# A change to a kernel

A Trainium2 kernel in Tile. Each change is traced through the code before it is run; then its result is given, and at the end why.

## The inputs

From the reference program:

~~~python
D_MODEL = 2048
BATCH = 1
SEQ = 512
DEPTH = 1
DEC_BATCH = 8
DEC_SEQ = 1
PAST_LEN = 4096
PAGE_SIZE = 128
MIX_WIDTH = D_MODEL
DN_WIDTH = MIX_WIDTH // 2
DN_HEADS = 8
DN_HEAD_DIM = DN_WIDTH // DN_HEADS
CONV_W = 4
CHUNK = 64
POOL_WIDTH = MIX_WIDTH - DN_WIDTH
POOL_WINDOWS = (2, 4, 8, 16)
N_POOL_GROUPS = len(POOL_WINDOWS)
POOL_GROUP = POOL_WIDTH // N_POOL_GROUPS
POOL_BUF = max(POOL_WINDOWS) - 1
D_FF = -(-8 * D_MODEL // (3 * 256)) * 256
IN_COLS = 4 * DN_WIDTH + 2 * DN_HEADS + POOL_WIDTH
EPS = 1e-6
kernel_name = "hymba_gdn_pool_decoder_step"
_drawn_inputs = setup_inputs
def setup_inputs(seed: int = 0) -> dict:
    key = jax.random.key(seed)
    ks = jax.random.split(key, 20)
    f32 = jnp.float32
    def nrm(k, shape, scale):
        return jax.random.normal(k, shape, f32) * scale
    x_prompt = nrm(ks[0], (BATCH, SEQ, D_MODEL), 1.0)
    x_sample = nrm(ks[1], (DEC_BATCH, DEC_SEQ, D_MODEL), 1.0)
    state_delta = nrm(ks[2], (DEPTH, DEC_BATCH, DN_HEADS, DN_HEAD_DIM, DN_HEAD_DIM), DN_HEAD_DIM ** -0.5)
    state_conv = nrm(ks[3], (DEPTH, DEC_BATCH, CONV_W - 1, 3 * DN_WIDTH), 1.0)
    state_pool = nrm(ks[4], (DEPTH, DEC_BATCH, POOL_BUF, POOL_WIDTH), 1.0)
    norm_mix = 1.0 + nrm(ks[5], (DEPTH, D_MODEL), 0.02)
    w_in = nrm(ks[6], (DEPTH, D_MODEL, IN_COLS), D_MODEL ** -0.5)
    conv_w = nrm(ks[7], (DEPTH, CONV_W, 3 * DN_WIDTH), CONV_W ** -0.5)
    a_log = jnp.log(jax.random.uniform(ks[8], (DEPTH, DN_HEADS), f32, 1.0, 16.0))
    dt = jnp.exp(jax.random.uniform(ks[9], (DEPTH, DN_HEADS), f32, math.log(1e-3), math.log(1e-1)))
    dt_bias = dt + jnp.log(-jnp.expm1(-dt))
    dn_norm = 1.0 + nrm(ks[10], (DEPTH, DN_HEAD_DIM), 0.02)
    w_pool = nrm(ks[11], (DEPTH, N_POOL_GROUPS, POOL_GROUP, POOL_GROUP), POOL_GROUP ** -0.5)
    pool_scale = 1.0 + nrm(ks[12], (DEPTH, POOL_WIDTH), 0.1)
    w_out = nrm(ks[13], (DEPTH, MIX_WIDTH, D_MODEL), (2 * DEPTH * MIX_WIDTH) ** -0.5)
    norm_ffn = 1.0 + nrm(ks[14], (DEPTH, D_MODEL), 0.02)
    w_gate_up = nrm(ks[15], (DEPTH, D_MODEL, 2 * D_FF), D_MODEL ** -0.5)
    w_down = nrm(ks[16], (DEPTH, D_FF, D_MODEL), (2 * DEPTH * D_FF) ** -0.5)
    norm_final = 1.0 + nrm(ks[17], (D_MODEL,), 0.02)
    return {"x_prompt": x_prompt, "x_sample": x_sample,
            "state_delta": state_delta, "state_conv": state_conv, "state_pool": state_pool,
            "norm_mix": norm_mix, "w_in": w_in, "conv_w": conv_w, "a_log": a_log,
            "dt_bias": dt_bias, "dn_norm": dn_norm, "w_pool": w_pool, "pool_scale": pool_scale,
            "w_out": w_out, "norm_ffn": norm_ffn, "w_gate_up": w_gate_up, "w_down": w_down,
            "norm_final": norm_final}
def setup_inputs(seed=0):
    import zlib
    import numpy as np
    out = dict(_drawn_inputs(seed))
    spreads = {}
    factors = {'dn_norm': 8.0, 'norm_ffn': 5.457, 'norm_final': 2.816}
    for name, (base, spread) in spreads.items():
        noise = np.random.default_rng([zlib.crc32(name.encode()), seed]).standard_normal(out[name].shape)
        drawn = base * np.exp(spread * noise) if base else spread * noise
        out[name] = __import__('jax').numpy.asarray(drawn.astype(out[name].dtype))
    for name, factor in factors.items():
        out[name] = (out[name] * factor).astype(out[name].dtype)
    return out
~~~

## The kernel

This version passes the check below. Parts that the changes do not touch are left out, as marked.

~~~python
from contextlib import ExitStack
import concourse.bass as bass
import concourse.tile as tile
from concourse import mybir
from concourse._compat import with_exitstack
from concourse.masks import make_identity
F32 = mybir.dt.float32
F32R = mybir.dt.float32r
I32 = mybir.dt.int32
AF = mybir.ActivationFunctionType
ALU = mybir.AluOpType
AX = mybir.AxisListType
PSUM = bass.MemoryType.PSUM
DRAM = bass.MemoryType.DRAM
P = 128
D = 2048
KT = D // P
NB = 8
SEQ = 512
NTOK = NB + SEQ
H = 8
NCH = 4
# ... lines 23 to 26 left out
CHUNKS = ((0, 264), (264, 520))
HALF = NTOK // 2
FP = FT // 2
SIZES = (7, 7, 8)
HG = 8
BUFS = {
    "ext": 2, "y": 1, "ys": 2, "g3": 3, "junk": 1, "ss": 2, "rr": 2, "nb": 1, "u": 1, "tm": 2, "xt_": 1, "uu": 2,
# ... lines 34 to 37 left out
class Weave:
    def __init__(self):
        self.tracks, self.wait, self.now = ([], []), [0, 0], 0
    def add(self, task, track=0, delay=0):
        self.tracks[track].append((task, self.now + delay))
    def step(self):
        self.now += 1
        for i, tasks in enumerate(self.tracks):
            self.wait[i] -= 1
            while tasks and self.wait[i] <= 0 and self.now >= tasks[0][1]:
                n = next(tasks[0][0], None)
                if n is None:
# ... lines 50 to 52 left out
    def finish(self, track):
        while self.tracks[track]:
            self.step()
@with_exitstack
def decoder_kernel(ctx, tc, x_prompt, x_sample, state_delta, state_conv, state_pool, norm_mix, w_in,
# ... lines 58 to 61 left out
    te, act, dve, pool, sp = nc.tensor, nc.scalar, nc.vector, nc.gpsimd, nc.sync
    const = ctx.enter_context(tc.tile_pool(name="const", bufs=1))
    dram = ctx.enter_context(tc.tile_pool(name="dram", bufs=1, space=DRAM))
    ps_mm = ctx.enter_context(tc.tile_pool(name="ps_mm", bufs=3, space=PSUM))
    ps_dn = ctx.enter_context(tc.tile_pool(name="ps_dn", bufs=5, space=PSUM))
    wpl = ctx.enter_context(tc.tile_pool(name="wpl", bufs=3))
    xs_ = ExitStack()
    xpl = xs_.enter_context(tc.tile_pool(name="xpl", bufs=1))
    mpl = ctx.enter_context(tc.tile_pool(name="mpl", bufs=1, side="right"))
    c1s = ExitStack()
    c1 = c1s.enter_context(tc.tile_pool(name="c1", bufs=1, side="right"))
    def pst():
        return ps_dn.tile([P, 512], F32, tag="dn", name="dn")
    ident = const.tile([P, P], F32, name="ident")
    make_identity(nc, ident)
    ones = const.tile([P, P], F32, name="ones")
    pool.memset(ones, 1.0)
    triu = c1.tile([P, P], F32, name="triu")
    pool.affine_select(out=triu, in_=ones, compare_op=ALU.is_ge, fill=0.0, base=0,
                       pattern=[[1, P]], channel_multiplier=-1)
    stril = c1.tile([P, P], F32, name="stril")
    pool.affine_select(out=stril, in_=ones, compare_op=ALU.is_gt, fill=0.0, base=0,
# ... lines 84 to 89 left out
    pool.affine_select(out=striu, in_=ones, compare_op=ALU.is_gt, fill=0.0, base=0,
# ... lines 91 to 93 left out
    for q in range(4):
        r = slice(32 * q, 32 * q + 32)
        pool.tensor_copy(i32[r, :], ident[r, r])
# ... lines 97 to 101 left out
    xh = xpl.tile([P, KT, NTOK], F32R, name="xh")
    xl = xpl.tile([P, KT, NTOK], F32R, name="xl")
    mixa = mpl.tile([P, 8, NTOK], F32, name="mixa")
    mixb = mpl.tile([P, 8, NTOK], F32, name="mixb")
    mix = [mixa[:, k, :] for k in range(8)] + [mixb[:, k, :] for k in range(8)]
    xhk = [xh[:, k, :] for k in range(KT)]
    xlk = [xl[:, k, :] for k in range(KT)]
    xs_d = dram.tile([KT, P, NTOK], F32, name="xs_d")
    h_d = dram.tile([KT, P, NTOK], F32, name="h_d")
    a_d = dram.tile([FP, P, 8, HALF], F32, name="a_d")
    weave = Weave()
    def granule(view, k0, n, mcols, parts=None):
# ... lines 114 to 119 left out
        def cut(eng, r=slice(0, f)):
            if eng is act:
# ... lines 122 to 124 left out
        if parts is None:
# ... lines 126 to 144 left out
    def accumulators():
        return [ps_mm.tile([P, c1 - c0], F32, tag="mm", name="mm") for c0, c1 in CHUNKS]
# ... lines 147 to 172 left out
    def part(hk, half, k0=0, k1=8):
        return (mixa, mixb)[hk][:, k0:k1, HALF * half:HALF * half + HALF]
    def subtract(dst, a, b, eng=dve):
        n = dst.shape[1]
        for r in (slice(0, n // 2), slice(n // 2, n)):
            eng.tensor_tensor(dst[:, r, :], a[:, r, :], b[:, r, :], op=ALU.subtract)
# ... lines 179 to 183 left out
    def pow_mhalf(out, src):
        n = src.shape[0]
        pool.tensor_tensor(out, src, mhalf[:n, :src.shape[1]], op=ALU.pow)
# ... lines 187 to 196 left out
    wba_raw = c1.tile([P, KT, 16], F32, name="wba_raw")
    wba = c1.tile([P, KT, 32], F32R, name="wba")
# ... lines 199 to 211 left out
    pre = pres.enter_context(tc.tile_pool(name="pre", bufs=1))
    ccs = pre.tile([P, NB, 24], F32, name="ccs")
    def columns():
        ext = pre.tile([P, 3 + SEQ], F32, tag="ext", name="ext", bufs=2)
# ... lines 216 to 223 left out
    with tc.tile_pool(name="ph0", bufs=2) as ph0, tc.high_priority(offset=10 * AHEAD), tc.manual_schedule():
        pr0 = ph0.tile([KT, P], F32, name="pr0", bufs=1)
        pr1 = ph0.tile([112, P], F32, name="pr1", bufs=1)
        pr2 = ph0.tile([32, P], F32, name="pr2", bufs=1)
        ss0 = ph0.tile([P, 10], F32, name="ss0", bufs=1)
        rs0 = ph0.tile([P, 8], F32, name="rs0", bufs=1)
        rb = ph0.tile([P, NTOK], F32, name="rb", bufs=1)
        sel = ph0.tile([P, NB], F32, name="sel", bufs=1)
        xts = [ph0.tile([P, D if ti else P], F32, name=f"xt{ti}", bufs=1) for ti in range(5)]
        def span(ti):
            return slice(NB + P * (ti - 1), NB + P * ti) if ti else slice(0, NB)
        def square_sums(ti, eng, cols=slice(0, D), j=0):
            src, out = xts[ti][:, cols], ss0[:, 2 * ti + j:2 * ti + j + 1]
            sq = ph0.tile([P, D // 2 if j else D], mybir.dt.bfloat16, name=f"sq{j}", bufs=1)[:, :src.shape[1]]
            if eng is act:
                act.activation(sq, src, AF.Square, accum_out=out)
            else:
                dve.scalar_tensor_tensor(sq, src, 1.0, src, op0=ALU.mult, op1=ALU.mult, accum_out=out)
        def roots(ti, parts=1):
# ... lines 243 to 246 left out
            pow_mhalf(r, s)
        def diagonal(ti):
            dg = ph0.tile([P, P], F32, name="dg")
            dve.tensor_scalar(dg, ident, rs0[:, ti:ti + 1], None, op0=ALU.mult)
            return dg
        def spread(dg):
            pb = pst()
            te.matmul(pb[:, :P], ones, dg, start=True, stop=True)
# ... lines 255 to 257 left out
        class Block:
# ... lines 259 to 264 left out
            def turn(self):
                self.pt = pt = pst()
                for kk in range(2):
                    for t in range(2):
                        c = 256 * kk + P * t
                        te.transpose(pt[:, c:c + P], xts[1 + 2 * self.ci + t][:, (self.k + kk) * P:(self.k + kk + 1) * P],
                                     ident)
            def fetch(self):
                act.copy(self.raw, self.pt.rearrange("p (k c) -> p k c", k=2))
            def norm(self, n=None):
                if not n:
                    self.xm = ph0.tile([P, 2, 256], F32, name="xm", bufs=4)
                c = slice(0, 256) if n is None else slice(P * n, P * n + P)
                r = slice(self.cols.start + c.start, self.cols.start + c.stop)
                for kk in range(2):
                    dve.scalar_tensor_tensor(self.xm[:, kk, c], self.pt[:, 256 * kk + c.start:256 * kk + c.stop],
                                             nmix(self.k + kk), rb[:, r], op0=ALU.mult, op1=ALU.mult)
# ... lines 282 to 288 left out
        w_first = weights(win_view(1024), KT, parts)
        w_second = weights(win_view(1024 + P), KT // 2, parts)
        raw3 = wpl.tile([P, HG * P], F32, tag="raw", name="raw")
        hi3, lo3 = (ph0.tile([P, HG * P], F32R, name=f"{x}3", bufs=1) for x in ("hi", "lo"))
# ... lines 293 to 309 left out
        sp.dma_start(adt[:, 0:H], a_log[0:1, :].broadcast_to([P, H]))
        sp.dma_start(adt[:, H:2 * H], dt_bias[0:1, :].broadcast_to([P, H]))
        pool.affine_select(out=sel, in_=ones[:, 0:NB], compare_op=ALU.is_ge, fill=0.0, base=0,
                           pattern=[[-KT, NB]], channel_multiplier=1)
        pool.affine_select(out=sel, in_=sel, compare_op=ALU.is_ge, fill=0.0, base=KT - 1,
                           pattern=[[KT, NB]], channel_multiplier=-1)
# ... lines 316 to 318 left out
        half = slice(0, D // 2), slice(D // 2, D)
# ... lines 320 to 322 left out
        def second(ci, j):
            if acc_second[ci] is None:
                acc_second[ci] = ps_mm.tile([P, CHUNKS[ci][1] - CHUNKS[ci][0]], F32, tag="mm", name="mm")
            for k in (2 * j, 2 * j + 1):
                step(acc_second, w_second, xhk, xlk, ci, k)
        def spill(kg):
            m, r = (mixa, mixb)[kg // 2], slice(4 * (kg % 2), 4 * (kg % 2) + 4)
            pool.dma_start(xs_d[4 * kg:4 * kg + 4].rearrange("k p c -> p k c"), m[:, r, :])
# ... lines 331 to 333 left out
        te.transpose(ptp[:, 0:KT], pr0, ident[:KT, :KT])
        pt0 = pst()
        te.transpose(pt0[:, 0:P], xts[0], ident)
        roots(1, 2)
        square_sums(0, act, slice(0, P))
        dve.tensor_copy(prm[:, 96:112], ptp[:, 0:KT])
        sb = ph0.tile([P, P], F32, name="sb", bufs=1)
        dve.tensor_scalar(sb, ones, ss0[:, 0:1], None, op0=ALU.mult)
        pb = pst()
        te.matmul(pb[:, :NB], sb, sel, start=True, stop=True)
        for h in range(2):
            act.copy((mixa, mixb)[h][:, :, 0:NB],
                     pt0[:, 0:P].rearrange("p (b k) -> p k b", k=KT)[:, 8 * h:8 * h + 8, :])
        dve.tensor_scalar(rb[:, 0:NB], pb[:, :NB], 1.0 / D, EPS, op0=ALU.mult, op1=ALU.add)
        pow_mhalf(rb[:, 0:NB], rb[:, 0:NB])
# ... lines 349 to 361 left out
        xms = ph0.tile([P, KT, NB], F32, name="xms", bufs=1)
        for h in range(2):
            r = slice(8 * h, 8 * h + 8)
            dve.tensor_tensor(xms[:, r, :], (mixa, mixb)[h][:, :, 0:NB],
                              prm[:, 96 + 8 * h:104 + 8 * h].rearrange("p (k o) -> p k o", o=1)
                              .broadcast_to([P, 8, NB]), op=ALU.mult)
        on_all(2, pb2)
        B[0].norm(1)
        dve.tensor_tensor(xms, xms, rb[:, 0:NB].rearrange("p (o b) -> p o b", o=1).broadcast_to([P, KT, NB]),
# ... lines 371 to 431 left out
        te.transpose(ptq[:, 0:112], pr1, ident[:112, :112])
# ... lines 433 to 435 left out
        te.transpose(ptq[:, 0:25], pr2[:25, :], ident[:25, :25])
# ... lines 437 to 441 left out
    with ExitStack() as p1:
        p1.enter_context(tc.manual_schedule(engines={mybir.EngineType.PE}))
        gt = p1.enter_context(tc.tile_pool(name="gt", bufs=1))
        d1 = p1.enter_context(tc.tile_pool(name="d1", bufs=1))
        def d1tile(tag, shape, name, dtype=F32):
            return (pre if tag == "ext" else d1).tile(shape, dtype, tag=tag, name=name, bufs=BUFS[tag])
        def scratch(*tags):
            width = {"nb": 1024, "u": 1024}
            tiles = [[d1tile(t, [P, width.get(t, SEQ)], "sc_" + t), 0] for t in tags]
            def take(n):
                for x in tiles:
# ... lines 453 to 463 left out
        def gates():
            take = scratch("aq", "g3")
            bas = d1tile("s0", [32, NTOK], "bas")
            for c0, c1 in CHUNKS:
                pa = pst()[:32, :c1 - c0]
                for k in range(KT):
                    te.matmul(pa, wba[:, k, :], xh[:, k, c0:c1], start=(k == 0), stop=False)
                    te.matmul(pa, wba[:, k, :], xl[:, k, c0:c1], start=False, stop=(k == KT - 1))
# ... lines 472 to 475 left out
            pt = pst()
            for c in range(NCH):
                te.transpose(pt[:, 32 * c:32 * c + 32], bas[:, NB + P * c:NB + P * (c + 1)], ident[:32, :32])
            pt2 = pst()
            te.transpose(pt2[:NB, 0:32], bas[:, 0:NB], ident[:32, :32])
            bt2 = take(160).rearrange("p (c j) -> p c j", c=5)
            dve.memset(bt2[:, 4, :], 0.0)
            dve.tensor_copy(bt2[:, 0:4, :], pt[:, 0:128].rearrange("p (c j) -> p c j", c=4))
# ... lines 484 to 498 left out
            dve.tensor_tensor(ax, bt[:, :, 8:16], db.rearrange("p (o h) -> p o h", o=1).broadcast_to([P, 5, H]),
# ... lines 500 to 513 left out
            dve.scalar_tensor_tensor(gtok, ax, -1.0, al.rearrange("p (o h) -> p o h", o=1).broadcast_to([P, 5, H]),
# ... lines 515 to 520 left out
            te.matmul(pg[:, 64:96], ones, g4, start=True, stop=True)
# ... lines 522 to 537 left out
            dve.tensor_tensor(ds_, es.rearrange("p a (h o) -> p (a h) o", o=1).broadcast_to([NB, 2 * H, NB]),
                              ident[:NB, :NB].rearrange("p (o b) -> p o b", o=1).broadcast_to([NB, 2 * H, NB]),
# ... lines 540 to 542 left out
            te.matmul(pe_[:, 0:128], ones[:NB, :], ds_.rearrange("p a b -> p (a b)"), start=True, stop=True)
# ... lines 544 to 568 left out
        def turned(dst, pieces):
            for r0, tiles in pieces:
                pt = pst()
                n = 0
                for t in tiles:
                    m = t.shape[0]
                    te.transpose(pt[:, n:n + m], t, ident[:m, :m])
                    n += m
                dve.tensor_copy(dst[:, r0:r0 + n], pt[:, :n])
                yield 1
        def states():
# ... lines 580 to 586 left out
            for i in range(3):
                wv = prm[:, i * 24:(i + 1) * 24].rearrange("p (t o) -> p t o", o=1).broadcast_to([P, 24, NB])
                sv = sct[:, :, i, :].rearrange("p b t -> p t b")
                if i == 0:
                    pool.tensor_tensor(scv, sv, wv, op=ALU.mult)
                else:
                    pool.tensor_tensor(tm, sv, wv, op=ALU.mult)
# ... lines 594 to 622 left out
        def bc3(a):
            return a.rearrange("p (c o) -> p c o", o=1).broadcast_to([P, NCH, P])
        def ck(c):
            return slice(P * c, P * (c + 1))
        def qkv_tile(sec, h, out, ext=None):
            t = sec * 8 + h
            if ext is None:
                ext = columns()
                product(weights(win_view(sec * 1024 + h * P), KT), xhk, xlk,
# ... lines 632 to 638 left out
        def decay(h):
            gcb = d1tile("g3", [P, SEQ], "gcb")
            sp.dma_start(gcb, gcr_d[h:h + 1, :].broadcast_to([P, SEQ]))
# ... lines 642 to 647 left out
        def squares(src, ss):
            junk = d1tile("junk", [P, P], "junk")
            for c in range(NCH):
                act.activation(junk, src[:, ck(c)], AF.Square, accum_out=ss[:, c:c + 1])
        def keys(h):
# ... lines 653 to 659 left out
            for c in range(NCH):
                te.transpose(ktp[:, ck(c)], kT[:, ck(c)], ident)
            ss = d1tile("ss", [P, NCH], "ss")
            squares(ktp, ss)
            dve.tensor_scalar(ss, ss, EPS, None, op0=ALU.add)
            rr = d1tile("rr", [P, NCH], "rr")
            pow_mhalf(rr, ss)
# ... lines 667 to 669 left out
            dve.tensor_tensor(ik, ss, rr, op=ALU.mult)
# ... lines 671 to 683 left out
        def eliminate(b):
# ... lines 685 to 691 left out
            for t in range(31, 0, -1):
# ... lines 693 to 695 left out
                dve.tensor_tensor(tv, nb[:, 0:t, t:t + 1].broadcast_to([64, t, w]),
                                  u[:, t:t + 1, t:32].broadcast_to([64, t, w]), op=ALU.mult)
# ... lines 698 to 703 left out
        def delta(h, qT, vT):
# ... lines 705 to 718 left out
            for c in range(NCH):
                te.transpose(qtp[:, ck(c)], qT[:, ck(c)], ident)
            ss = d1tile("ss", [P, NCH], "ss")
            squares(qtp, ss)
            dve.tensor_scalar(ss, ss, EPS, None, op0=ALU.add)
            fq = d1tile("fq", [P, NCH], "fq")
            pow_mhalf(fq, ss)
# ... lines 726 to 729 left out
            for it in range(3):
# ... lines 731 to 744 left out
                if it == 1:
                    vtp = pst()
                    for c in range(NCH):
                        te.transpose(vtp[:, ck(c)], vT[:, ck(c)], ident)
# ... lines 749 to 753 left out
            for c in range(NCH):
                if S is None:
# ... lines 756 to 772 left out
                if S is None:
# ... lines 774 to 777 left out
                te.matmul(op_[:, ck(c)], aq[:, ck(c)], W, start=(S is None), stop=True)
# ... lines 779 to 787 left out
            pow_mhalf(ro, so)
# ... lines 789 to 792 left out
        def gate(h, on):
            otp = pst()
            for c in range(NCH):
                te.transpose(otp[:, ck(c)], on[:, ck(c)], ident)
            yield 1
            dve.scalar_tensor_tensor(mix[h][:, NB:NTOK], otp, dnw, mix[h][:, NB:NTOK], op0=ALU.mult, op1=ALU.mult)
        smp = {}
        def sample_norms():
# ... lines 801 to 803 left out
            dve.tensor_tensor(ys, ccs.rearrange("p b t -> p t b"),
                              prm[:, 72:96].rearrange("p (t o) -> p t o", o=1).broadcast_to([P, 24, NB]), op=ALU.mult)
# ... lines 806 to 809 left out
            kk, qq = kqs[:, :, :, 0], kqs[:, :, :, 1]
            sq = take(192).rearrange("p (a h b) -> p a h b", a=3, h=H)
            pool.tensor_tensor(sq[:, 0], kk, kk, op=ALU.mult)
            pool.tensor_tensor(sq[:, 1], qq, qq, op=ALU.mult)
            pool.tensor_tensor(sq[:, 2], kk, qq, op=ALU.mult)
            yield 8
            pn = pst()
            te.matmul(pn[:, 0:192], ones, sq.rearrange("p a h b -> p (a h b)"), start=True, stop=True)
            nv = take(128)
            dve.tensor_scalar(nv, pn[:, 0:128], EPS, None, op0=ALU.add)
            kqd = take(HB)
            dve.tensor_copy(kqd, pn[:, 128:192])
# ... lines 822 to 824 left out
            dve.tensor_tensor(kns, kk, rn[:, 0:64].rearrange("p (h b) -> p h b", h=H), op=ALU.mult)
# ... lines 826 to 836 left out
        def sample_out():
# ... lines 838 to 856 left out
            te.matmul(po[:, 0:HB], ones, t1, start=True, stop=True)
# ... lines 858 to 864 left out
            te.transpose(pu[:HB, 0:P], us, ident)
# ... lines 866 to 869 left out
        def conv_out():
            for half in range(2):
                pt = pst()
                te.transpose(pt[:96, 0:P], ccs[:, 4 * half:4 * half + 4, :].rearrange("p b t -> p (b t)"), ident)
                st = d1tile("st", [P, P], "st")
                dve.tensor_copy(st[:96, :], pt[:96, 0:P])
# ... lines 876 to 879 left out
            pt = pst()
            te.transpose(pt[:72, 0:P], ccp.rearrange("p j t -> p (j t)"), ident)
            st = d1tile("st", [P, P], "st")
            dve.tensor_copy(st[:72, :], pt[:72, 0:P])
            sp.dma_start(nc_prompt[0, 0].rearrange("j (t p) -> (j t) p", p=P), st[:72, :])
        def z_tile(h):
            w = weights(win_view(3072 + h * P), KT)
            def evict(ci, c0, c1, acc):
                act.activation(mix[h][:, c0:c1], acc, AF.Silu)
            product(w, xhk, xlk, evict)
        wpv = w_pool[0].rearrange("g (k p) c -> p g k c", p=P)
        def pool_tile(t, operands):
            gi = t // 2
            win = 2 << gi
            w = weights(win_view(4112 + t * P), KT)
# ... lines 895 to 906 left out
            while d < win:
# ... lines 908 to 913 left out
            pw = d1tile("s2", [P, NTOK], "pw")
            dve.scalar_tensor_tensor(pw[:, NB:NTOK], cur[:, 15:527], 1.0 / win, pe0[:, 15:527],
# ... lines 916 to 921 left out
        def pool_mix(gi, dh, dl):
            hi, lo = granule(wpv[:, gi], 0, 2, 256)
            yield 1
            for mo in range(2):
                w = [(hi[:, k, mo * P:(mo + 1) * P], lo[:, k, mo * P:(mo + 1) * P]) for k in range(2)]
                m = 8 + 2 * gi + mo
                for ci, (c0, c1) in enumerate(CHUNKS):
# ... lines 929 to 931 left out
                    with tc.high_priority(offset=AHEAD):
                        act.activation(mix[m][:, c0:c1], acc[ci], AF.Copy, scale=pscale(m - 8))
                    yield 1
        def pool_out():
            pt = pst()
            te.transpose(pt[:64, 0:P], pcs.rearrange("p b t -> p (b t)"), ident)
            st = d1tile("st", [P, P], "st")
            dve.tensor_copy(st[:64, :], pt[:64, 0:P])
# ... lines 940 to 942 left out
            pt = pst()
            te.transpose(pt[:120, 0:P], pcp.rearrange("p j t -> p (j t)"), ident)
            st = d1tile("st", [P, P], "st")
            dve.tensor_copy(st[:120, :], pt[:120, 0:P])
# ... lines 947 to 977 left out
        def operands(t):
            gi = t // 2
            if gi not in splits:
                tags = ("ext", "ext") if gi == 3 else (("aq", "vs"), ("qts", "xt_"))[gi % 2]
                dh = [d1tile(x, [P, NTOK], "dh", F32R) for x in tags]
                dl = [d1tile("kd", [P, NTOK], "dl", F32R) for _ in range(2)]
# ... lines 984 to 992 left out
        for k in order[:14]:
            split(xhk[k], xlk[k], mix[k])
        w = weights(w_out[0].rearrange("(k p) c -> p k c", p=P)[:, :, 8 * P:9 * P], KT)
        acc_out = [ps_mm.tile([P, HALF], F32, tag="mm", name="mm") for _ in range(3)]
        def step_out(i, half):
            k = order[i]
            (wh, wl), c = w[k], slice(HALF * half, HALF * half + HALF)
            acc = acc_out[2 if half else k // 8]
            start, stop = i == 0 or not half and i == 8, i == KT - 1 or not half and i == 7
# ... lines 1002 to 1004 left out
        for i in range(KT + SKEW):
            if i == 14:
                weave.finish(1)
                for k in order[14:]:
                    split(xhk[k], xlk[k], mix[k])
            if i < KT:
# ... lines 1011 to 1018 left out
    def stacked(name, bufs=1, side="left"):
        stack = ExitStack()
        return stack, stack.enter_context(tc.tile_pool(name=name, bufs=bufs, side=side, reuse_waits="tile"))
    f12s, f12 = stacked("f12", side="right")
    def form_tiles(pool_, name):
        return tuple(pool_.tile([P, 8, HALF], F32R, name=name + x) for x in "hl")
# ... lines 1025 to 1028 left out
    sqa = p2a.tile([P, NTOK], F32, name="sqa")
    rb2 = p2a.tile([P, NTOK], F32, name="rb2")
    p2s, p2 = stacked("p2", side="right")
    cm = p2.tile([P, 3, HALF], F32, name="cmo")
    wov = w_out[0].rearrange("(k p) c -> p k c", p=P)
    forms = {"B11": (xh[:, 0:8, 0:HALF], xl[:, 0:8, 0:HALF]), "B21": (xh[:, 8:16, 0:HALF], xl[:, 8:16, 0:HALF]),
             "B22": (xh[:, 8:16, HALF:], xl[:, 8:16, HALF:]), "T1": (xh[:, 0:8, HALF:], xl[:, 0:8, HALF:]),
             "T2": b11, "T3": b21, "T4": form_tiles(t4p, "t4o")}
    wgv = w_gate_up[0].rearrange("(k p) c -> p k c", p=P)
    FORM = {"M1": ("A11", "B11"), "M2": ("A12", "B21"), "M3": ("S4", "B22"), "M4": ("A22", "T4"),
            "M5": ("S1", "T1"), "M6": ("S2", "T2"), "M7": ("S3", "T3")}
    FIRST = ("M1", "M2", "M4", "M7", "M6", "M5", "M3")
    LASTLY = ("M1", "M7", "M6", "M5", "M3", "M2", "M4")
    STEADY = ("M1", "M4", "M7", "M6", "M5", "M2", "M3")
    fb = mixb.rearrange("p k c -> p (k c)")
    quarters = mixa[:, 0:4, :].rearrange("p k c -> p (k c)").rearrange("p (q c) -> p q c", q=8)
    rows = [mix[m] for m in (4, 5, 10, 11, 12, 13, 14, 15)]
    def load_raw(src, t=None):
        if t is None:
# ... lines 1048 to 1064 left out
    class Pair:
        def __init__(self, view, out):
            self.view, self.out, self.raw, self.w, self.bank, self.between = view, out, {}, {}, {}, {}
# ... lines 1068 to 1077 left out
        def multiply(self, n):
            self.bank[n] = self.take()
            w, form = FORM[n]
            k0 = 0
            for k, task in self.between.get(n, ()):
                if k > k0:
                    passes(self.bank[n], self.w[w], form, stop=False, ks=range(k0, k))
                task()
                k0 = k
            passes(self.bank[n], self.w[w], form, ks=range(k0, self.w[w][0].shape[1]))
        def take(self):
            return pst()[:, :HALF]
        def combine(self, n):
            m1, u2, u3 = (cm[:, q, :] for q in range(3))
            b = self.bank
            if n == "M1":
                act.copy(m1, b[n])
            elif n == "M6":
                dve.tensor_tensor(u2, m1, b[n], op=ALU.add)
                dve.tensor_tensor(u3, u2, b["M7"], op=ALU.add)
                self.out(1, 0, u3, b["M4"])
# ... lines 1099 to 1101 left out
            elif n == "M2":
# ... lines 1103 to 1105 left out
        def plain(self, hook):
            w = self.w
            a, (b0, *c) = [pst()[:, :HALF] for _ in range(2)], [pst()[:, :HALF] for _ in range(3)]
# ... lines 1109 to 1120 left out
            passes(c[0], w["A12"], "B22", start=False)
            b1 = pst()[:, :HALF]
            passes(b1, w["A22"], "B21")
            hook(3)
            self.out(0, 1, cm[:, 0, :], c[0])
            self.out(1, 0, cm[:, 1, :], b1)
            passes(c[1], w["A22"], "B22", start=False)
            hook(4)
            self.out(1, 1, cm[:, 1, :], c[1])
    class LastPair(Pair):
        def __init__(self, view, to, done):
            super().__init__(view, None)
            self.to, self.done = to, done
        def take(self):
            return ps_mm.tile([P, HALF], F32, tag="mm", name="mm")
        def add(self, name):
            r = self.raw
            a, b, dst, op = {"S3": ("A11", "A21", "A21", ALU.subtract), "S2": ("A22", "S3", "S3", ALU.subtract),
                             "S1": ("S2", "A11", "A11", ALU.add), "S4": ("A12", "S2", "S2", ALU.subtract)}[name]
            r[name] = r[dst]
            dve.tensor_tensor(r[name], r[a], r[b], op=op)
        def combine(self, n):
            m1, u2, u3 = (cm[:, q, :] for q in range(3))
            p = self.bank[n]
            def add(x, a, b=None):
                dve.tensor_tensor(x, a, x if b is None else b, op=ALU.add)
            if n == "M1":
                act.copy(m1, p)
                add(self.to(0, 0), m1)
            elif n == "M7":
                add(u3, p, m1)
            elif n == "M6":
                add(u3, p)
                add(u2, p, m1)
                add(self.to(1, 1), u3)
                add(self.to(1, 0), u3)
            elif n == "M5":
                add(self.to(1, 1), p)
# ... lines 1159 to 1164 stand in the diff
            elif n == "M2":
                add(self.to(0, 0), p)
                self.done(0, 0)
            elif n == "M4":
                add(self.to(1, 0), p)
                self.done(1, 0)
    def strassen(pairs, r21, hook, extra, order=FIRST):
        steps = [(q, n) for q in range(len(pairs)) for n in (order if q == len(pairs) - 1 else STEADY)]
        def block(i):
            return (pairs[steps[i][0]], FORM[steps[i][1]][0]) if i < len(steps) else (None, "")
        for i, (q, n) in enumerate(steps):
            j = i % 7
            hook(q, j)
            if q + 1 < len(pairs):
                swap = q + 2 == len(pairs) and order is FIRST
                name = {0: "A21", 2: "A11", 3: "A12" if swap else "A22", 4: "A22" if swap else "A12"}.get(j)
                if name:
                    pairs[q + 1].load(name, r21 if name == "A21" else None)
            (p, name), (p4, name4) = block(i + 3), block(i + 4)
            pool_ = extra if i % 4 == 0 else wpl
            lastly = isinstance(p4 or p, LastPair)
            if name4 in ("S1", "S2", "S3") and not lastly:
                p4.add(name4)
            if name and (name != "S4" or lastly):
                p.cut(name, pool_)
            if name4 == "S4" or name4[:1] == "S" and lastly:
                p4.add(name4)
            pairs[q].multiply(n)
            pairs[q].combine(n)
            if name == "S4" and not lastly:
                p.cut(name, pool_)
    def gate_out(i, half, a, b):
        c = slice(HALF * half, HALF * half + HALF)
        dve.tensor_tensor(sg[:, i, c], a, b, op=ALU.add)
        act.activation(sg[:, i, c], sg[:, i, c], AF.Silu)
    def up_out(i, half, a, b):
        dve.tensor_tensor(quarters[:, 4 + 2 * i + half, :], a, b, op=ALU.add)
# ... lines 1202 to 1214 left out
    def sample_state(i):
# ... lines 1216 to 1221 left out
        pool.dma_start(ub.rearrange("p b v -> p (b v)"),
                       u_d[r0:r0 + 4, :].rearrange("(o b) v -> o (b v)", o=1).broadcast_to([P, 4 * P]))
        yield
        kv = kns[:, h, bs].rearrange("p (b o) -> p b o", o=1).broadcast_to([P, 4, P])
        eg = sgb[:, 0, h, bs].rearrange("p (b o) -> p b o", o=1).broadcast_to([P, 4, P])
# ... lines 1227 to 1232 left out
    def roots(half):
        pn = pst()
        for j, t0 in enumerate((0, P, HALF - P)):
            te.matmul(pn[:, 2 * j:2 * j + 2], sqa[:, HALF * half + t0:HALF * half + t0 + P], ones[:, 0:2],
                      start=True, stop=True)
        sv = p2a.tile([P, 3], F32, tag="sv", name="sv")
        rv = p2a.tile([P, 3], F32, tag="rv", name="rv")
        dve.tensor_scalar(sv, pn[:, 0:6].rearrange("p (j o) -> p j o", o=2)[:, :, 0], 1.0 / D, EPS,
                          op0=ALU.mult, op1=ALU.add)
        pow_mhalf(rv, sv)
        return rv
    def diagonals(rv):
        dg = p2a.tile([P, HALF], F32, tag="dg", name="dg", bufs=1)
        for j, (t0, n) in enumerate(((0, P), (P, P), (2 * P, HALF - 2 * P))):
            dve.tensor_scalar(dg[:, t0:t0 + n], ident[:, P - n:P], rv[:, j:j + 1], None, op0=ALU.mult)
        return dg
    def spread(half, dg):
        pb = pst()[:, :HALF]
        te.matmul(pb, ones, dg, start=True, stop=True)
        act.copy(rb2[:, HALF * half:HALF * half + HALF], pb)
# ... lines 1253 to 1256 left out
    def normed(hk, half, k0, k1, eng=dve):
        x, rb = part(hk, half, k0, k1), rb2[:, HALF * half:HALF * half + HALF]
        eng.tensor_tensor(x, x, rb.rearrange("p (o c) -> p o c", o=1).broadcast_to([P, k1 - k0, HALF]), op=ALU.mult)
    def mix_t1(k0, k1, eng=dve):
        x = part(0, 0, k0, k1)
        eng.tensor_tensor(x, part(0, 1, k0, k1), x, op=ALU.subtract)
# ... lines 1263 to 1270 left out
    def out_pair(m0):
        def out(i, half, a, b):
            x = mix[m0 + i][:, HALF * half:HALF * half + HALF]
# ... lines 1274 to 1278 left out
    def squares_out(now=False):
        while ready and (now or ready[0][1] + 1 < clock[0]):
            m, _ = ready.pop(0)
            sq = p2.tile([P, NTOK], F32, tag="sq", name="sq")
            act.activation(sq, mix[m], AF.Square)
            pool.dma_start(h_d[m], mix[m])
            (dve if now else pool).tensor_tensor(sqa, sqa, sq, op=ALU.add)
            weigh.append((m, clock[0] + 3))
        while weigh and (now or weigh[0][1] <= clock[0]):
            m, _ = weigh.pop(0)
            act.activation(mix[m], mix[m], AF.Copy, scale=nffn(m))
    PAIRS = (10, 12, 0, 2, 4, 6)
    ops = [out_pair(m) for m in PAIRS]
    last = out_pair(KT - 2)
    r21o = fb[:, 6 * NTOK:6 * NTOK + HG * P]
    xr = p2.tile([P, NTOK], F32, name="xr")
# ... lines 1295 to 1304 left out
    pool.dma_start(mix[9], xs_d[9])
    acc9 = [pst()[:, :HALF] for _ in range(3)]
    def add9(*parts):
        for x, c in parts:
            dve.tensor_tensor(mix[9][:, halves[c]], mix[9][:, halves[c]], acc9[x], op=ALU.add)
# ... lines 1310 to 1313 left out
    for m in (10, 11):
        pool.dma_start(mix[m], xs_d[m])
    ops[0].cut("A22")
    ops[0].add("S3")
    halves = slice(0, HALF), slice(HALF, NTOK)
    for c in halves:
        dve.tensor_tensor(xr[:, c], xr[:, c], acc_out[0], op=ALU.add)
    for half, c in enumerate(halves):
        dve.tensor_tensor(mix[8][:, c], xr[:, c], acc_out[1 + half], op=ALU.add)
    act.activation(sqa, mix[8], AF.Square)
    pool.dma_start(h_d[8], mix[8])
# ... lines 1325 to 1335 left out
    def between(q, j):
        clock[0] += 1
        squares_out()
        if j == 0 and q + 1 < len(ops):
            for m in (PAIRS[q + 1], PAIRS[q + 1] + 1):
                pool.dma_start(mix[m], xs_d[m])
        if q == len(ops) - 1:
            for x in {0: ("+A21",), 2: ("+A11",), 3: ("+A12",), 4: ("+A22",), 5: ("A11",), 6: ("A21",)}.get(j, ()):
                if x[0] == "+":
                    last.load(x[1:], r21o if x == "+A21" else None)
                else:
                    last.cut(x)
            if j == 5:
                gu[0].load("A11")
    strassen(ops, r21o, between, sc0, STEADY)
    for m in (KT - 2, KT - 1):
        pool.dma_start(mix[m], xs_d[m])
    acc_a, acc_b, acc_c = ([pst()[:, :HALF] for _ in range(2)] for _ in range(3))
    w = last.w
    def place(pair, name, hold):
        hi, lo = (hold.rearrange("p k c -> p (k c)")[:, j * HG * P:(j + 1) * HG * P] for j in range(2))
        raw = pair.raw[name]
        act.copy(hi, raw)
        dve.tensor_tensor(lo, raw, hi.bitcast(F32), op=ALU.subtract)
        pair.w[name] = [x.rearrange("p (k c) -> p k c", c=P) for x in (hi, lo)]
# ... lines 1361 to 1377 left out
    def add_to(i, half, acc):
        x = mix[KT - 2 + i][:, HALF * half:HALF * half + HALF]
        dve.tensor_tensor(x, x, acc, op=ALU.add)
    def finish(i, half, acc):
        c = slice(HALF * half, HALF * half + HALF)
        add_to(i, half, acc)
        sq = p2.tile([P, NTOK], F32, tag="sq", name="sq")[:, c]
        act.activation(sq, mix[KT - 2 + i][:, c], AF.Square)
        act.dma_start(h_d[KT - 2 + i][:, c], mix[KT - 2 + i][:, c])
        return sq, c
    def total(sq, c):
        dve.tensor_tensor(sqa[:, c], sqa[:, c], sq, op=ALU.add)
    last.cut("A12")
    gu[0].load("A21")
    passes(acc_a[0], w["A11"], "B11")
    last.cut("A22", sc0)
# ... lines 1394 to 1397 left out
        for half in range(2):
# ... lines 1399 to 1409 left out
    rv = roots(0)
    passes(acc_c[0], w["A11"], "T1", stop=False, ks=range(6, 8))
    passes(acc_c[1], w["A21"], "T1", stop=False, ks=range(5))
    spread(0, diagonals(rv))
# ... lines 1414 to 1429 left out
    cm = cmp_.tile([P, 3, HALF], F32, name="cm")
    sg = cmp_.tile([P, 2, NTOK], F32, name="sg")
# ... lines 1432 to 1436 left out
    def two():
        return [pst()[:, :HALF] for _ in range(2)]
    c0 = [ps_mm.tile([P, HALF], F32, tag="mm", name="mm") for _ in range(2)]
    a0 = two()
    halves = slice(0, HALF), slice(HALF, NTOK)
    w0, w1 = gu[0].w, gu[1].w
    passes(a0[0], w0["A11"], "B11")
    rv = roots(1)
# ... lines 1445 to 1447 left out
    dg = diagonals(rv)
# ... lines 1449 to 1477 left out
    c1 = [ps_mm.tile([P, HALF], F32, tag="mm", name="mm"), pst()[:, :HALF]]
# ... lines 1479 to 1499 left out
    t4h = fl.tile([P, 8, HALF], F32R, name="T4h")
    flls, fll = stacked("fll", side="right")
    forms["T4"] = (t4h, fll.tile([P, 8, HALF], F32R, name="T4l"))
# ... lines 1503 to 1508 left out
    up_out(0, 1, cm[:, 0, :], c1[0])
    gu[2].cut("S3")
    gu[2].add("S2")
    up_out(1, 0, cm[:, 1, :], h1[1])
    up_out(1, 1, cm[:, 1, :], c1[1])
    QUARTER = ("B11", "B12", "B21", "B22", "T1", "T2", "T3", "T4")
    wdq = w_down[0].rearrange("(q j p) c -> p q j c", j=2, p=P)
    stage, spare, staged = [], [], {}
    def fetch(name, part_):
        n = SIZES[part_]
        staged[name] = []
        for r in range(0, n, 2):
            k = min(2, n - r)
            if part_ == 0:
                st = rows[len(spare) % len(rows)]
                spare.append(name)
            else:
                st = stage[-1][1].tile([P, NTOK], F32, tag="st", name="st", bufs=7)
            st = st.rearrange("p (k c) -> p k c", k=2)[:, 0:k, :]
            fp = sum(SIZES[:part_]) + r
            pool.dma_start(st, a_d[fp:fp + k, :, QUARTER.index(name), :].rearrange("k p c -> p k c"))
            staged[name].append((r, st))
    def fill(name, part_):
        if name not in staged:
            fetch(name, part_)
        hi, lo = forms[name]
        for r, st in staged.pop(name):
            k = st.shape[1]
            act.copy(hi[:, r:r + k, :], st)
            dve.tensor_tensor(lo[:, r:r + k, :], st, hi[:, r:r + k, :].bitcast(F32), op=ALU.subtract)
    adding = []
    def squares(now=False):
        if ready and (now or ready[0][3] < clock[0]):
            m, c0, c1, _ = ready.pop(0)
            x = mix[m][:, c0:c1]
            first = m == 2 * ORDER[0]
            sq = sq2 if first else wdp.tile([P, NTOK], F32, tag="sq", name="sq")
            act.activation(sq[:, c0:c1], x, AF.Square)
# ... lines 1547 to 1554 stand in the diff
        q0, q1 = sum(SIZES[:part_]), sum(SIZES[:part_ + 1])
        def view(i, j):
            return wdq[:, q0:q1, j, (2 * mp + i) * P:(2 * mp + i + 1) * P]
        def to(i, half):
            return mix[2 * mp + i][:, HALF * half:HALF * half + HALF]
        def out(i, half, a, b):
            x = to(i, half)
            dve.tensor_tensor(x, x, a, op=ALU.add)
            dve.tensor_tensor(x, x, b, op=ALU.add)
# ... lines 1564 to 1575 stand in the diff
    ORDER = (3, 2, 5, 6, 7, 4, 0, 1)
    dps = [[down_pair(part_, mp) for mp in ORDER] for part_ in range(len(SIZES))]
    r21s = fb[:, 0:HG * P], sg.rearrange("p i c -> p (i c)")[:, 0:HG * P]
    TAIL = {0: ("+A21",), 2: ("+A11",), 3: ("+A12",), 4: ("+A22",), 5: ("A11",), 6: ("A21",)}
    LAST = {0: ("+A11", "+A21", "+A12", "T3"), 1: ("+A22", "B11"), 2: ("A11",), 3: ("T1", "A21"), 4: ("A12", "B21", "<B22")}
    HEAD = {0: ("B22", "+A11", "+A22", "+A21"), 1: ("+A12",), 2: ("A11", "S3", "T2"), 3: ("A22",), 4: ("-S3", "S2")}
    def turn(events, p, r21, part_=0):
        for x in events:
            if x[0] == "+":
                p.load(x[1:], r21 if x == "+A21" else None)
            elif x[0] in "A-":
                p.cut(x.strip("-"))
            elif x[0] == "S":
                p.add(x)
            elif x[0] == "<":
                fetch(x[1:], part_)
            else:
                fill(x, part_)
    def run(pairs, r21, hook=None, order=FIRST, last=None):
        if stage:
            stage.pop()[0].close()
        def during(q, j):
            if hook:
                hook(q, j)
            if last and q == len(pairs) - 1:
                turn(TAIL.get(j, ()), last, r21)
        xcs, xcp = stacked("xc")
        strassen(pairs, r21, during, xcp, order)
        xcs.close()
        stage.append(stacked("st"))
    def cross(part_, last, done=None, then=None):
        r21, r21_ = r21s if part_ == 0 else r21s[1:] * 2
        last.cut("A12")
        fill("T4", part_)
        last.plain(lambda step: turn(LAST[step], dps[part_][0], r21, part_))
        if done:
            done()
        dps[part_][0].plain(lambda step: turn(HEAD[step], dps[part_][1], r21_, part_))
        if then:
            then()
    def hidden(q, j):
        if j == 1 and q % 2 == 0:
            gated(q // 2)
            to_dram(q // 2)
        if q % 2 == 1 and j in (0, 3) and q < 32:
            next(states[q // 2])
# ... lines 1622 to 1668 stand in the diff
    states = [sample_state(i) for i in range(16)]
    run(gu[2:-1], r21s[0], hidden, STEADY, gu[-1])
    sss.close()
    for m in (6, 7):
        pool.dma_start(mix[m], h_d[m])
    cross(0, gu[-1], lambda: gated(FP - 1), lambda: to_dram(FP - 1))
    for mp in ORDER[1:]:
        for m in (2 * mp, 2 * mp + 1):
            pool.dma_start(mix[m], h_d[m])
    for part_ in range(1, len(SIZES)):
        run(dps[part_ - 1][1:-1], r21s[1], None, STEADY, dps[part_ - 1][-1])
        cross(part_, dps[part_ - 1][-1])
# ... lines 1681 to 1698 stand in the diff
    cms.close()
    for x in (wds, flls, f12s):
        x.close()
_INS = ['x_prompt', 'x_sample', 'state_delta', 'state_conv', 'state_pool', 'norm_mix', 'w_in', 'conv_w',
        'a_log', 'dt_bias', 'dn_norm', 'w_pool', 'pool_scale', 'w_out', 'norm_ffn', 'w_gate_up', 'w_down',
        'norm_final']
_OUTS = [((1, 512, 2048), 'float32'), ((8, 1, 2048), 'float32'), ((1, 1, 8, 128, 128), 'float32'),
         ((1, 1, 3, 3072), 'float32'), ((1, 1, 15, 1024), 'float32'), ((1, 8, 8, 128, 128), 'float32'),
         ((1, 8, 3, 3072), 'float32'), ((1, 8, 15, 1024), 'float32')]
def kernel(**inputs):
    import numpy as _np
    import concourse.bacc as _bacc
    import concourse.tile as _tile
    from concourse import mybir as _mybir
    from concourse.bass_utils import run_bass_kernel_spmd as _run
    nc = _bacc.Bacc("TRN2", target_bir_lowering=False, num_devices=1)
    arrays, args = {}, []
    for name in _INS:
        a = _np.ascontiguousarray(inputs[name])
        arrays[f"in_{name}_dram"] = a
        args.append(nc.dram_tensor(f"in_{name}_dram", a.shape, _mybir.dt.from_np(a.dtype), kind="ExternalInput").ap())
    for i, (shape, dtype) in enumerate(_OUTS):
        dt = _mybir.dt.from_np(_np.dtype(dtype))
        args.append(nc.dram_tensor(f"out_{i}_dram", shape, dt, kind="ExternalOutput").ap())
    with _tile.TileContext(nc) as tc:
        decoder_kernel(tc, *args)
    r = _run(nc, [arrays], core_ids=[0])
    return tuple(r.results[0][f"out_{i}_dram"] for i in range(len(_OUTS)))
~~~

## The check

Each version is built for the chip and then run in the instruction-level simulator with its race detector on. The run must end, and the outputs must be finite and agree with the reference within bounds. A version can fail by a data race, a semaphore race, a deadlock, NaN or inf, wrong values, a read of memory that it has not written, or a refusal by the build. The simulator fills memory that was never written with NaN and refuses most reads of bytes that still belong to an earlier tile. Tile gives a tile its slot at its first write; tiles of one tag take their slots in the order in which the code first writes them, while other ready work may be reordered; a deadlock over slots is found when the kernel is built.

## Change 1, to the kernel above

~~~diff
--- before.py
+++ after.py
@@ -1159,6 +1159,7 @@
                 self.done(1, 1)
                 add(u2, p)
                 add(self.to(0, 1), u2)
+                self.done(None, 1)
             elif n == "M3":
                 add(self.to(0, 1), p)
                 self.done(0, 1)
@@ -1547,8 +1548,10 @@
             act.activation(x, x, AF.Copy, scale=nfin(m))
             if not first:
                 adding.append((sq[:, c0:c1], sq2[:, c0:c1]))
-    def add_up(eng=dve):
-        while adding:
+    late = {}
+    def add_up(eng=dve, n=9):
+        while adding and n:
+            n -= 1
             sq, total = adding.pop(0)
             eng.tensor_tensor(total, total, sq, op=ALU.add)
     def down_pair(part_, mp):
@@ -1564,12 +1567,20 @@
             if half and part_ == len(SIZES) - 1:
                 ready.append((2 * mp + i, 0, NTOK, clock[0]))
         def done(i, half):
+            if i is None:
+                add_up(n=1)
+                return
             m, c = 2 * mp + i, slice(HALF * half, HALF * half + HALF)
-            add_up()
-            sq = wdp.tile([P, NTOK], F32, tag="sq", name="sq")[:, c]
+            last = half in late
+            sq = sql[:, c] if last else wdp.tile([P, HALF], F32, tag="sqh", name="sqh")
             act.activation(sq, mix[m][:, c], AF.Square)
             act.activation(mix[m][:, c], mix[m][:, c], AF.Copy, scale=nfin(m))
-            dve.tensor_tensor(sq2[:, c], sq2[:, c], sq, op=ALU.add)
+            if last:
+                if half:
+                    add_up()
+                dve.tensor_tensor(sq2[:, c], sq2[:, c], late[half], op=ALU.add)
+            else:
+                late[half] = sq
         if part_ == len(SIZES) - 1 and mp == ORDER[-1]:
             return LastPair(view, to, done)
         return Pair(view, out)
@@ -1622,47 +1633,63 @@
     rv, fins, smps = {}, [], {}
     def tile_(t):
         return slice(NB + P * t, NB + P * t + P)
-    def token_roots(tiles, samples=False):
+    def token_roots(tiles):
         pn = pst()
-        n = len(tiles) + samples
         for j, t in enumerate(tiles):
-            te.matmul(pn[:, 2 * j:2 * j + 2], sq2[:, tile_(t)], ones[:, 0:2], start=True, stop=True)
-        if samples:
-            ss = smps["ss"] = wdp.tile([P, P], F32, tag="sq", name="sqs")
-            dve.tensor_copy(ss.rearrange("p (b k) -> p b k", b=NB),
-                            sq2[:, 0:NB].rearrange("p (b o) -> p b o", o=1).broadcast_to([P, NB, KT]))
-            te.matmul(pn[:, 2 * n - 2:2 * n], ss, ones[:, 0:2], start=True, stop=True)
-        sv = wdp.tile([P, 3], F32, tag="sv", name="sv", bufs=2)
-        rs = wdp.tile([P, 3], F32, tag="rv", name="rv", bufs=2)
+            c = tile_(t)
+            te.matmul(pn[:, 2 * j:2 * j + 2], sq2[:, c], ones[:, 0:2], start=True, stop=False)
+            te.matmul(pn[:, 2 * j:2 * j + 2], sql[:, c], ones[:, 0:2], start=False, stop=True)
+        finish_roots(pn, tiles)
+    def finish_roots(pn, tiles):
+        n = len(tiles)
+        sv = wdp.tile([P, 2], F32, tag="sv", name="sv", bufs=3)
+        rs = wdp.tile([P, 2], F32, tag="rv", name="rv", bufs=3)
         dve.tensor_scalar(sv[:, :n], pn[:, 0:2 * n].rearrange("p (j o) -> p j o", o=2)[:, :, 0], 1.0 / D, EPS,
                           op0=ALU.mult, op1=ALU.add)
-        for j in range(n):
-            pow_mhalf(rs[:, j:j + 1], sv[:, j:j + 1])
-            rv[tiles[j] if j < len(tiles) else "s"] = rs[:, j:j + 1]
-    def tokens(t, pairs=((2, 3), (1, 0))):
-        for pair in pairs:
+        pow_mhalf(rs[:, :n], sv[:, :n])
+        for j, t in enumerate(tiles):
+            rv[t] = rs[:, j:j + 1]
+    def sample_roots():
+        s8 = wdp.tile([P, NB], F32, name="s8")
+        dve.tensor_tensor(s8, sq2[:, 0:NB], sql[:, 0:NB], op=ALU.add)
+        ss = wdp.tile([P, P], F32, name="sqs")
+        dve.tensor_copy(ss.rearrange("p (b k) -> p b k", b=NB),
+                        s8.rearrange("p (b o) -> p b o", o=1).broadcast_to([P, NB, KT]))
+        pn = pst()
+        te.matmul(pn[:, 0:2], ss, ones[:, 0:2], start=True, stop=True)
+        finish_roots(pn, ("s",))
+    turned_ = {}
+    def turn_tokens(t, kgs, bank=None):
+        for kg in kgs:
+            pt = turned_[t, kg] = (bank or pst)()
+            for kk in range(4):
+                te.transpose(pt[:, kk * P:(kk + 1) * P], mix[4 * kg + kk][:, tile_(t)], ident)
+    def out_tokens(t):
+        for pair in ((2, 3), (1, 0)):
             ot = (fins[0][1] if fins else wpl).tile([P, HG * P], F32, tag="ot" if fins else "raw", name="ot")
             for kg in pair:
-                pt = pst()
-                for kk in range(4):
-                    te.transpose(pt[:, kk * P:(kk + 1) * P], mix[4 * kg + kk][:, tile_(t)], ident)
-                o = ot[:, 512 * (kg % 2):512 * (kg % 2) + 512]
+                o, pt = ot[:, 512 * (kg % 2):512 * (kg % 2) + 512], turned_[t, kg]
                 if kg % 2 == 0:
                     act.activation(o, pt, AF.Copy, scale=rv[t])
                 else:
                     dve.tensor_scalar(o, pt, rv[t], None, op0=ALU.mult)
             sp.dma_start(y_prompt[0][P * t:P * t + P, 512 * min(pair):512 * (max(pair) + 1)], ot)
+    def wide_bank():
+        return ps_mm.tile([P, 512], F32, tag="mm", name="mm")
     def sample_rows():
         xs = fins[0][1].tile([P, P], F32, name="xs", bufs=1)
         for m in range(2):
             dve.tensor_copy(xs.rearrange("p (b k) -> p k b", b=NB)[:, 8 * m:8 * m + 8, :], (mixa, mixb)[m][:, :, 0:NB])
+        return xs
+    def sample_out_rows(xs):
         pt = pst()
         te.transpose(pt[:, 0:P], xs, ident)
         o = fins[0][1].tile([P, P], F32, name="os", bufs=1)
         dve.tensor_scalar(o, pt[:, 0:P], rv["s"], None, op0=ALU.mult)
         sp.dma_start(y_sample.rearrange("b s (k p) -> (b s k) p", p=P), o)
     def sums(q, j):
-        add_up(pool if q < 6 else dve)
+        if q < len(dps[-1]) - 2:
+            add_up(pool)
         squares()
         clock[0] += 1
     sss, ssp = stacked("ss", 2, "right")
@@ -1681,18 +1708,27 @@
     stage.pop()[0].close()
     wds, wdp = stacked("wd", side="right")
     sq2 = wdp.tile([P, NTOK], F32, name="sq2")
+    sql = wdp.tile([P, NTOK], F32, name="sql")
     lastp = dps[-1][-1]
-    lastp.between["M4"] = [(0, lambda: token_roots((2, 3))), (4, lambda: tokens(2))]
+    lastp.between["M2"] = [(4, lambda: turn_tokens(2, (2, 3, 1)))]
+    lastp.between["M4"] = [(1, lambda: token_roots((2, 3))), (5, lambda: turn_tokens(2, (0,))), (6, lambda: out_tokens(2))]
     run(dps[-1][1:], r21s[1], sums, LASTLY)
     stage.pop()[0].close()
     for x in ("T4", "T3", "T2"):
         fls[x].close()
     fins.append(stacked("fin", 6))
-    tokens(3)
-    token_roots((0, 1), True)
-    tokens(0)
-    sample_rows()
-    tokens(1)
+    turn_tokens(3, (2, 3, 1))
+    token_roots((0, 1))
+    turn_tokens(3, (0,))
+    out_tokens(3)
+    sample_roots()
+    turn_tokens(0, (2, 3, 1), wide_bank)
+    turn_tokens(0, (0,))
+    xs = sample_rows()
+    turn_tokens(1, (2, 3, 1, 0))
+    out_tokens(0)
+    sample_out_rows(xs)
+    out_tokens(1)
     fins[0][0].close()
     for x in ("T1", "B22"):
         fls[x].close()
~~~

### Trace

1. Hunks, in order.
   - The M5 arm of `LastPair.combine` gains `self.done(None, 1)`.
   - `late = {}` is new, and `add_up` takes a count `n=9`.
   - `done` now uses `sql` and a half-width tag `sqh`, and holds the first square of each half in `late`.
   - `token_roots` accumulates two matmuls per tile. `finish_roots` and `sample_roots` are new, using `s8`, `sqs`, and `sv`/`rv` with 3 buffers.
   - `tokens` splits into `turn_tokens` (PSUM banks kept in `turned_`) and `out_tokens`. `wide_bank` uses tag `mm`, and the sample rows are split in two.
   - `sums` calls `add_up(pool)` only for q < 6.
   - `sql` is allocated, the `between` lists change, and the tail is reordered.

2. The last pair, with HALF=260 and LASTLY = M1, M7, M6, M5, M3, M2, M4.
   - At M5, `done(1, 1)` finds `late` empty, so it squares mix[3][:, 260:520] into `sqh` #1 and sets late[1].
   - At M3, `done(0, 1)` is `last`. It writes `sql[:, 260:520]`, drains `adding`, and adds late[1] to sq2.
   - At M2, `done(0, 0)` writes `sqh` #2 and sets late[0].
   - At M4, `done(1, 0)` writes `sql[:, 0:260]` and adds late[0].
   - `stacked("wd", side="right")` gives `sqh` one slot. The reader of #1 is traced at M3, before the write of #2 at M2. Both halves of `sql` are written, and each of the four squares is counted once.

3. Are the destinations final when squared? to(1,1) receives u3 at M6 and p at M5, then `done(1, 1)`. to(0,1) receives u2 at M5 and p at M3. to(0,0) receives m1 and M2. to(1,0) receives u3 and M4. The new `done(None, 1)` returns before it computes an index from `i`, so None never reaches `2 * mp + i`.

4. Tag `sq` in `wdp` also has one buffer. Could a square be taken while the earlier one is still unread?
   - Let the clock be b+j before hook j of q=5. STEADY puts M5 at j=4 and M3 at j=6. The Pair arms for M5 and M3 are left out; `out` appends to `ready` when `half` is 1.
   - If M5 yields (1,1), mix[1] is stamped b+5 and popped at j=6. Its square A joins `adding` after that hook's `add_up`.
   - mix[0] is stamped b+7. Hook q=6, j=0 compares b+7 < b+7, which is false. At j=1 it is popped, and square B is traced while A has no traced reader.
   - A's add comes only at `done(None, 1)`, at j=3. The passing version would have emitted it at q=6, j=0.

5. Does that order form a cycle? B's write needs the slot of A. A's release needs the DVE add `total, total, sq`, whose operands are A and sq2, and neither depends on B. The only work behind B is the scaling of mix[0], first needed by `turn_tokens(2, (0,))` in M4. The ACT weight copies and the matmuls M1 to M5 do not need it. Ready work may pass the blocked square, and the printed `manual_schedule` blocks end before this phase. A is therefore added and released, and B follows. The late reader costs waiting, without a cycle. B is drained at M3 by `if half: add_up()`, and `ready` is empty by then.

6. Roots for tiles 2 and 3. The columns are 264:392 and 392:520, inside half 1, complete in sq2 and `sql` after M3. The call sits at k=1 of M4. In bank `pn`, columns 0:2 get start then accumulate; afterwards columns 2:4 get start and accumulate. The Trainium skill's PSUM page says a start clears bits of the whole bank but leaves data. Group 0 is already closed when group 1 starts, so its sum stands. Splitting M4 at 1, 5 and 6 gives passes 0:1, 1:5, 5:6 and 6:8. The interior of `passes` is left out; M4 was already split at 4 through the same arguments.

7. Banks of tag `dn`, five in all.
   - M2 turns kg 2, 3, 1: three. M4 adds `pn` and kg 0: five. `out_tokens(2)` then reads all four turned banks. The products of `LastPair` take `mm`.
   - Tail: tile 3 takes three, `pn` one, kg 0 one, then `out_tokens(3)` frees them.
   - `sample_roots` takes one, read at once. Tile 0 puts kg 2, 3, 1 in the three `mm` banks, whose M3, M2 and M4 readers are already traced, and kg 0 in `dn`. Tile 1 takes four, giving five held.
   - `out_tokens(0)` is traced before `sample_out_rows` asks for another bank, so a release precedes it.
   - A [P,512] fp32 tile is 2048 bytes, exactly one bank.

8. What do the early transposes read? `turn_tokens(2, (2, 3, 1))` reads mix[4..15]. The late pairs are mp 0 and 1, which are mix[0..3], all in kg 0. mp 4, holding mix[8] and mix[9], finishes at q=4 and is scaled by about q=5, j=1. The kg 0 transpose follows M3, when mix[2] and mix[3] have a scaled half 1. Tile 1 spans 136:264, across both halves, and is read only after `run`.

9. Scalars and rows. `sv` and `rv` are taken three times with three buffers, so rv[3] lives until `out_tokens(3)`. `pow_mhalf` on two columns fits `mhalf`, which already served eight for `rb[:, 0:NB]`. `s8` adds written columns 0:8, and `sqs` keeps the b-major order of `xs`. GpSimd touches only SBUF here. `ot` in `fin` is used for tiles 3, 0 and 1: six tiles, six buffers.

10. Space. `wdp` grows by 2080 (`sql`), 1040 (`sqh`), 512 (`sqs`), 32 (`s8`) and a few small bytes, near 3.7 KB. The full total cannot be formed, since several pools are partly left out. `st` with 7 × 2080 = 14560 bytes is closed before `wd` opens. The new phase holds `wd` at about 8.0 KB plus an `xc` of two 4096-byte halves if it holds one granule, about 16.2 KB. That is roughly 1.6 KB above the 14560 bytes of `st`; with the full total not formed, room is a residual risk.

11. Forecast. No certain fault appears. The riskiest new access is square B taking the single `sq` slot before A's reader is traced; `add_up(n=1)` in `done(None, 1)` closes it, since that add depends on nothing behind B. Next come a build refusal for space and a slot deadlock if the scheduler were stricter. The version should pass.

Verdict before the run: it passes the check (chance of passing: 79 in 100).

### Result

The version deadlocked.

~~~text
DeadlockException: Deadlock detected!
Tile sq_25232 (needed by I-25233, InstActivation from kernel.py::1547) is waiting for a slot of tag 'sq' (without tag= or offset=, a tile's tag is its name) of pool 'wd' (bufs=1); all of that tag's slots are held by sq_25165.
If the tiles on a line above must be live at the same time, raise bufs= for their tag or give some of them another tag.
  line 1759, in kernel: with _tile.TileContext(nc) as tc:
~~~

## Trying a fix

I-25233 is the Square in `squares`, for mix[0] at q=6, j=1. Its tile sq_25232 needs the one `sq` slot of `wd`, held by sq_25165, mix[1]'s square from q=5, j=6. The change's `if q < len(dps[-1]) - 2` skips the add at q=6, j=0; `done(None, 1)` emits it only at M5, j=3. Step 4 gives that order, but step 5 misses a cycle in code order: behind the blocked Square on ACT stands the j=1 weight cut of S4, whose DVE part, as in `place`, likely waits for its ACT copy and stands before the late add on DVE. The scheduler evidently found no way round. The held square must be read before j=1. Calling `done(None, 1)` in the M1 arm does so without another 2080-byte buffer and keeps Pool adds out of the last pair.

~~~diff
--- before.py
+++ after.py
@@ -1148,4 +1148,5 @@
                 act.copy(m1, p)
                 add(self.to(0, 0), m1)
+                self.done(None, 1)
             elif n == "M7":
                 add(u3, p, m1)
@@ -1160,5 +1161,4 @@
                 add(u2, p)
                 add(self.to(0, 1), u2)
-                self.done(None, 1)
             elif n == "M3":
                 add(self.to(0, 1), p)
~~~

The add of mix[1]'s square is now written at q=6, j=0, after M1 and before mix[0]'s square asks for the slot. The second square stays until M3, and no later line writes tag `sq`. `sqh` #1 is read at M3 before #2 is written at M2. Bank counts and space do not grow. The remaining risks are the space total, never formed, and a slot deadlock in the reordered tail that the first one hid. Chance of passing: 83 in 100.

The patched version passed the check.

The run confirms that draining one square in the M1 arm removes the deadlock; the patched version was not run on a chip. It cures the fault at the cost of a fixed earlier place for that DVE add, with the rest of the change kept. A second `sq` buffer was another candidate, not tried. That the two squares are mix[1]'s and mix[0]'s rests on left-out M5 and M3 arms, and the cycle through the S4 cut on a left-out `cut`; neither was tested.

## Why change 1 failed

A holder of a one-slot tag must be released before the next tile of that tag can be written. The rule comes from the message. When the release stands behind the new write in the code, the build can go on only if it can move past that write as far as the holder's last reader. Before the change, the unconditional `add_up(pool if q < 6 else dve)` drained `adding` in every hook before `squares` took the slot again.

On a chip. The build stops while the instructions are being ordered, so no program exists and nothing reaches a chip.

The trace in hindsight. Step 5 went wrong. It closed the pair of squares that step 4 had found with "Ready work may pass the blocked square" and "The late reader costs waiting, without a cycle". It checked only data dependences (the operands of the add, and what needs the scaled mix[0]), and assumed that the scheduler would move past a write with no slot, all the way to an add traced two steps later. That some ready work may be reordered does not promise this.

The printed code gave the warning: `tag="sq"` with the pool's default of one buffer, and no `add_up` between two writes once the q=6 call was removed. Step 11 repeated the error by naming `add_up(n=1)` at M5 as what closes the risk; the same call in the M1 arm does close it in the patched version. The bank plan of step 7 and the allocations of step 10 are unchanged in that version, which passed with them: 2080 + 1040 + 512 + 32 is 3664.

To carry over. When a change delays or skips the reader of a tag whose slots may all be held (here, one slot), list that tag's writes and readers in code order, across the boundary between loop steps. If the next write is traced before the last reader of the tile whose slot it needs, treat it as a likely slot deadlock where the engines keep their code order and that reader stands behind the new write or behind work that waits for it, even where that reader's operands do not depend on the new write.
